# Hybrid transformer block: convolution and three attention branches, gated merge, feed-forward

A Trainium2 kernel in Tile, and a series of changes to it. Each change is traced through the code, then its result is given.

The kernel normalizes `x`, transposes it to `xT`, modulates it with the `ada` columns and splits it into `hH` and `hL`, which stay in SBUF for all input projections. Inside `mix`, `proj` accumulates 24 matmuls per half into a `pmm` tile, and the results go through `stp` tiles to DRAM scratch. Three attention sections (top-k with `score`, cumulative, differential) and a 31-tap convolution read that scratch back and write `o_s`, with scores in `pss` and transposes and value sums in `ptt`. A merge with sigmoid gates, an output projection and a feed-forward part with `up` and `down` follow after `mix` closes. Tile places all semaphores, so what orders the work is data dependence and the slot counts of the pools.

## The inputs

The reference program's inputs, by name, type and shape:

~~~text
x: float32 [1, 1024, 1024]
c: float32 [1, 1024]
positions: int32 [1, 1024]
ada_w: float32 [1, 1024, 6144]
ada_b: float32 [1, 6144]
mix_pre_g: float32 [1, 1024]
mix_post_g: float32 [1, 1024]
ffn_pre_g: float32 [1, 1024]
ffn_post_g: float32 [1, 1024]
w_in: float32 [1, 1024, 6824]
conv_a_w: float32 [1, 31, 256]
conv_a_b: float32 [1, 256]
conv_a_ln_g: float32 [1, 256]
conv_a_ln_b: float32 [1, 256]
lam_q1: float32 [1, 32]
lam_k1: float32 [1, 32]
lam_q2: float32 [1, 32]
lam_k2: float32 [1, 32]
diff_subln_g: float32 [1, 64]
w_branch: float32 [1, 4, 256, 1024]
w_out: float32 [1, 1024, 1024]
w_up: float32 [1, 1024, 5632]
ffn_conv_w: float32 [1, 3, 5632]
ffn_conv_b: float32 [1, 5632]
w_down: float32 [1, 2816, 1024]
~~~

## The kernel

This version passes the check below. Parts that the changes do not touch are left out, as marked.

~~~python
import math
from contextlib import ExitStack
import numpy as np
import concourse.bass as bass
import concourse.tile as tile
from concourse import mybir
from concourse._compat import with_exitstack
F32 = mybir.dt.float32
F32R = mybir.dt.float32r
BF = mybir.dt.bfloat16
I32 = mybir.dt.int32
U16 = mybir.dt.uint16
AF = mybir.ActivationFunctionType
OP = mybir.AluOpType
AX = mybir.AxisListType
PSUM = bass.MemoryType.PSUM
DRAM = bass.MemoryType.DRAM
S = 1024
D = 1024
P = 128
NK = D // P
NT = S // P
DFF = 2816
NF = DFF // P
EPS = 1e-6
TOPK = 256
NEG = -1.0e30
O_UA, O_QB, O_KB, O_VB = 0, 512, 768, 1024
O_QC, O_KC, O_VC = 1280, 1536, 1792
O_QD, O_KD, O_VD, O_QI, O_KI, O_WI, O_G = 2048, 2304, 2368, 2432, 2688, 2720, 2728
def _halves(base, heads, hd):
    h = hd // 2
    lo = [base + j * hd + i for j in range(heads) for i in range(h)]
    return lo + [v + h for v in lo]
# ... lines 35 to 55 left out
W_TILES = _w_in_tiles()
W_INDEX = {(n, i): j for j, (n, i, _) in enumerate(W_TILES)}
NW = len(W_TILES)
ADA_BLOCKS = []
# ... lines 60 to 66 left out
PK = {}
def _pk(name, n, _c=[0]):
    PK[name] = (_c[0], n)
    _c[0] += n
    return _c[0]
for _n, _w in (("c", 8), ("adab", 32), ("g1", 8), ("g2", 8), ("caw", 62), ("cab", 2),
               ("lng", 2), ("lnb", 2), ("sub", 1), ("fw", 132), ("fb", 44), ("lam", 128),
               ("inv16", 1), ("inv32", 1), ("sgn", 1), ("nb", 6), ("dn", 6)):
    PKN = _pk(_n, _w)
TWO_PI = 2.0 * math.pi
# ... lines 77 to 79 left out
MAGIC = 12582912.0
@with_exitstack
def tile_hybrid_block(ctx, tc, x, pos, ada, pk, cst, rows, w_in, w_br, w_out, w_up, w_dn, out):
    nc = tc.nc
    V, G, A, PE = nc.vector, nc.gpsimd, nc.scalar, nc.tensor
    def dma(o, i):
        return nc.sync.dma_start(o, i)
    fix = ctx.enter_context(tc.tile_pool(name="fix", bufs=1))
    dram = ctx.enter_context(tc.tile_pool(name="dram", bufs=1, space=DRAM))
    pkt = fix.tile([P, PKN], F32, name="pkt")
    dma(pkt, pk)
    def pc(name, a=0, b=None):
        o, n = PK[name]
        return pkt[:, o + a:o + (n if b is None else b)]
    ctile = fix.tile([P, 4 * P], F32, name="ctile")
    ident = ctile[:, 0:P]
    blk64 = ctile[:, 3 * P:4 * P]
    identb = fix.tile([P, P], BF, name="identb")
    maskb = fix.tile([P, P], BF, name="maskb")
    maskc = fix.tile([P, P], BF, name="maskc")
    ones = fix.tile([P, P], F32, name="ones")
    V.memset(ones, 1.0)
    zcol = fix.tile([P, 4], F32, name="zcol")
# ... lines 103 to 107 left out
    A1 = fix.tile([P, NK], F32, name="A1")
    B1 = fix.tile([P, NK], F32, name="B1")
    A2 = fix.tile([P, NK], F32, name="A2")
    B2 = fix.tile([P, NK], F32, name="B2")
    neglam = fix.tile([P, 1], F32, name="neglam")
    qk_s = dram.tile([14, 2 * P, S], F32, name="qk_s")
    v_s = dram.tile([5, P, S], F32, name="v_s")
    ua_s = dram.tile([4, P, S], F32, name="ua_s")
    sg_s = dram.tile([32, P, S], F32, name="sg_s")
    o_s = dram.tile([8, P, S], F32, name="o_s")
    x1_s = dram.tile([NT, P, D], F32, name="x1_s")
    QK = {}
    def qkslot(n, i):
        if (n, i) not in QK:
            QK[(n, i)] = len(QK)
        return QK[(n, i)]
    def dap(t, off, ap):
        return bass.AP(tensor=t.tensor, offset=t.offset + off, ap=ap)
    wp = ctx.enter_context(tc.tile_pool(name="wp", bufs=4))
    wr = ctx.enter_context(tc.tile_pool(name="wr", bufs=2))
    mdp = ctx.enter_context(tc.tile_pool(name="mdp", bufs=2))
    def split_w(src, pool=None):
        pool = pool or wp
        raw = wr.tile([P, D], F32, name="wraw", tag="w")
        dma(raw, src)
        hi = pool.tile([P, D], F32R, name="whi", tag="w")
        lo = pool.tile([P, D], F32R, name="wlo", tag="w")
        A.copy(hi, raw)
        G.tensor_tensor(out=lo, in0=raw, in1=hi.bitcast(F32), op=OP.subtract)
        return hi, lo
    cst_c = fix.tile([P, 8, 32], F32, name="cst_c")
    V.memset(cst_c, 0.0)
    cact = fix.tile([P, 8], F32, name="cact")
    def ada_chunk(m, pool_ps, tag):
        ps = pool_ps.tile([P, 512], F32, name="adaps", tag=tag)
        for g in range(4):
            pt = wr.tile([P, D], F32, name="adaw", tag="w")
            dma(pt, ada[m, g])
            for r in range(2):
                PE.matmul(ps[32 * g:32 * g + 32], cst_c[:, 2 * g + r, :], pt[:, r * 512:r * 512 + 512],
                          start=(r == 0), stop=(r == 1), tile_position=(0, 32 * g))
        return ps
    def mod_cols(m, Adst, Bdst, gname, pool_ps, tag, stp, stag="st"):
        ps = ada_chunk(m, pool_ps, tag)
        e = stp.tile([P, 512], F32, name="adae", tag=stag)
        A.copy(e, ps)
        cp = pool_ps.tile([P, 512], F32, name="adac", tag=tag)
        for b in range(4):
            PE.matmul(cp[:, b:b + 1], e[:, b * P:(b + 1) * P], ones[:, 0:1], start=True, stop=True)
        mm = m % 4
        md = mdp.tile([P, 4], F32, name="md", tag="md")
        V.tensor_tensor(out=md, in0=cp[:, 0:4], in1=pc("adab", 4 * m, 4 * m + 4), op=OP.add)
        V.scalar_tensor_tensor(out=Adst[:, 2 * mm:2 * mm + 2], in0=md[:, 0:4:2], scalar=1.0,
                               in1=pc(gname, 2 * mm, 2 * mm + 2), op0=OP.add, op1=OP.mult)
        V.tensor_copy(Bdst[:, 2 * mm:2 * mm + 2], md[:, 1:4:2])
    def gate_row(gi, dst, pool, tag, pps, ptag):
        gb = pool.tile([P, D], F32, name="gb", tag=tag)
        dma(gb, dap(rows, (2 + gi) * D, [[0, P], [1, D]]))
        for hf in range(2):
            cs = slice(hf * 512, hf * 512 + 512)
            ps = ada_chunk(8 + 2 * gi + hf, pps, ptag)
            e = pool.tile([P, 512], F32, name="adae2", tag=tag)
            A.copy(e, ps)
            bc = pps.tile([P, 512], F32, name="gbc", tag=ptag)
            PE.matmul(bc, ones, e, start=True, stop=True)
            V.tensor_tensor(out=gb[:, cs], in0=gb[:, cs], in1=bc, op=OP.add)
        gp = pool.tile([P, D], F32, name="gp", tag=tag)
        dma(gp, dap(rows, gi * D, [[0, P], [1, D]]))
        V.tensor_tensor(out=dst, in0=gb, in1=gp, op=OP.mult)
    def rstd_of(ss, sm):
        V.tensor_scalar(out=sm[:, 1:2], in0=ss, scalar1=1.0 / D, scalar2=EPS, op0=OP.mult, op1=OP.add)
        A.activation(sm[:, 2:3], sm[:, 1:2], AF.Sqrt)
        V.reciprocal(sm[:, 3:4], sm[:, 2:3])
        V.tensor_tensor(out=sm[:, 4:5], in0=sm[:, 3:4], in1=sm[:, 3:4], op=OP.mult)
        V.tensor_tensor(out=sm[:, 4:5], in0=sm[:, 4:5], in1=sm[:, 1:2], op=OP.mult)
        V.tensor_scalar(out=sm[:, 4:5], in0=sm[:, 4:5], scalar1=-0.5, scalar2=1.5, op0=OP.mult, op1=OP.add)
        V.tensor_tensor(out=sm[:, 3:4], in0=sm[:, 3:4], in1=sm[:, 4:5], op=OP.mult)
    with ExitStack() as mix:
        hp = mix.enter_context(tc.tile_pool(name="hp", bufs=1))
        stp = mix.enter_context(tc.tile_pool(name="stp", bufs=6))
        pmm = mix.enter_context(tc.tile_pool(name="pmm", bufs=2, space=PSUM))
        pss = mix.enter_context(tc.tile_pool(name="pss", bufs=2, space=PSUM))
        ptt = mix.enter_context(tc.tile_pool(name="ptt", bufs=2, space=PSUM))
        hH = hp.tile([P, NK, S], F32R, name="hH")
        hL = hp.tile([P, NK, S], F32R, name="hL")
        tabctx = ExitStack()
        tabp = tabctx.enter_context(tc.tile_pool(name="tabp", bufs=1))
        tabs = {}
        with tc.tile_pool(name="xp", bufs=4) as xp, tc.tile_pool(name="xtp", bufs=1) as xtp:
            xT = xtp.tile([P, NK, S], F32, name="xT")
            ss = xtp.tile([P, NT], F32, name="ss")
            rs = xtp.tile([P, NT], F32, name="rs")
            xts = []
            for t in range(NT):
                xt = xp.tile([P, D], F32, name="xt", tag="xt")
                dma(xt, x[t * P:(t + 1) * P, :])
                if t == 0:
# ... lines 205 to 208 left out
                    A.activation(cact, pc("c"), AF.Silu)
                    V.tensor_copy(cst_c[:, :, 0], cact)
                junk = stp.tile([P, D], F32, name="junk", tag="st")
                A.activation(junk, xt, AF.Square, accum_out=ss[:, t:t + 1])
# ... lines 213 to 217 left out
                for j0 in (0, 4):
                    pt = ptt.tile([P, 4, P], F32, name="xtr", tag="t")
                    for j in range(4):
                        PE.transpose(pt[:, j, :], xt[:, (j0 + j) * P:(j0 + j + 1) * P], ident)
                    dst = xT[:, j0:j0 + 4, t * P:(t + 1) * P]
                    if j0:
                        A.copy(dst, pt)
                    else:
                        V.tensor_copy(dst, pt)
            posi = stp.tile([P, S], I32, name="posi", tag="st")
            dma(posi, dap(pos, 0, [[0, P], [1, S]]))
            posf = stp.tile([P, S], F32, name="posf", tag="st")
            V.tensor_copy(posf, posi)
            for kind in ("inv16", "inv32"):
                ang = stp.tile([P, S], F32, name="ang", tag="st")
                V.tensor_scalar(out=ang, in0=posf, scalar1=pc(kind), scalar2=None, op0=OP.mult)
                kk = stp.tile([P, S], F32, name="kk", tag="st")
# ... lines 235 to 242 left out
                sn = tabp.tile([P, S], F32, name="sin" + kind)
                cs = tabp.tile([P, S], F32, name="cos" + kind)
# ... lines 245 to 248 left out
            for m in range(4):
                mod_cols(m, A1, B1, "g1", pmm, "mm", stp)
                for j in (2 * m, 2 * m + 1):
                    V.tensor_scalar(out=xT[:, j, :], in0=xT[:, j, :], scalar1=A1[:, j:j + 1],
                                    scalar2=B1[:, j:j + 1], op0=OP.mult, op1=OP.add)
                    A.copy(hH[:, j, :], xT[:, j, :])
                    V.tensor_tensor(out=hL[:, j, :], in0=xT[:, j, :], in1=hH[:, j, :].bitcast(F32),
                                    op=OP.subtract)
        lamt = fix.tile([P, 32], F32, name="lamt")
        lams = fix.tile([P, 2], F32, name="lams")
# ... lines 259 to 266 left out
        def proj(name, i, consume):
            hi, lo = split_w(w_in[W_INDEX[(name, i)]])
            for hf in range(2):
                ps = pmm.tile([P, 512], F32, name="mm", tag="mm")
                n = 0
                cs = slice(hf * 512, hf * 512 + 512)
                for k in range(NK):
                    ks = slice(k * P, (k + 1) * P)
                    for a, b in ((hi, hH), (hi, hL), (lo, hH)):
                        PE.matmul(ps, a[:, ks], b[:, k, cs], start=(n == 0), stop=(n == 3 * NK - 1))
                        n += 1
                consume(hf, cs, ps)
        def store_hl(name, i, hi, lo, nh, rows_, halves):
            base = qkslot(name, i) * 2 * P * S
            for pcx, tl in ((0, hi), (1, lo)):
                tb = tl.bitcast(F32)
                if halves:
                    h = rows_ // 2
                    for f in range(2):
                        dma(dap(qk_s, base + (pcx * rows_ + f * h) * S,
                                [[2 * rows_ * S, nh], [S, h], [1, S]]),
                            tb[f * nh * h:(f + 1) * nh * h])
                else:
                    dma(dap(qk_s, base + pcx * rows_ * S, [[2 * rows_ * S, nh], [S, rows_], [1, S]]), tb)
        def rope_tile(name, i, kind, nh, hd, scale=None):
            cs_t, sn_t = tabs[kind]
            r = stp.tile([P, S], F32, name="r", tag="st")
            sw = stp.tile([P, S], F32, name="sw", tag="st")
            hi = stp.tile([P, S], F32R, name="rhi", tag="st")
            lo = stp.tile([P, S], F32R, name="rlo", tag="st")
            def consume(hf, cs, ps):
                A.copy(sw[0:64, cs], ps[64:128])
                A.copy(sw[64:128, cs], ps[0:64])
                V.tensor_tensor(out=r[:, cs], in0=ps, in1=cs_t[:, cs], op=OP.mult)
                V.tensor_tensor(out=sw[:, cs], in0=sw[:, cs], in1=sn_t[:, cs], op=OP.mult)
                V.tensor_tensor(out=r[:, cs], in0=r[:, cs], in1=sw[:, cs], op=OP.add)
                if scale is not None:
                    V.tensor_scalar(out=r[:, cs], in0=r[:, cs], scalar1=scale, scalar2=None, op0=OP.mult)
                A.copy(hi[:, cs], r[:, cs])
                V.tensor_tensor(out=lo[:, cs], in0=r[:, cs], in1=hi[:, cs].bitcast(F32), op=OP.subtract)
            proj(name, i, consume)
            store_hl(name, i, hi, lo, nh, hd, True)
        wiT = hp.tile([P, NT, 8], F32, name="wiT")
        vd = hp.tile([P, NT, 64], F32, name="vd")
        def small_tile(name, kind, extra):
            cs_t, sn_t = tabs[kind]
            r = stp.tile([P, S], F32, name="r", tag="st")
            sw = stp.tile([P, S], F32, name="sw", tag="st")
            hi = stp.tile([P, S], F32R, name="rhi", tag="st")
            lo = stp.tile([P, S], F32R, name="rlo", tag="st")
            def consume(hf, cs, ps):
                A.copy(sw[0:32, cs], ps[32:64])
                A.copy(sw[32:64, cs], ps[0:32])
                A.copy(sw[64:128, cs], ps[64:128])
                V.tensor_tensor(out=r[0:64, cs], in0=ps[0:64], in1=cs_t[0:64, cs], op=OP.mult)
                if extra is not None:
                    A.copy(r[64:96, cs], ps[0:32])
                V.tensor_tensor(out=sw[0:64, cs], in0=sw[0:64, cs], in1=sn_t[0:64, cs], op=OP.mult)
                V.tensor_tensor(out=r[0:32, cs], in0=r[0:32, cs], in1=sw[0:32, cs], op=OP.add)
                V.tensor_tensor(out=r[32:64, cs], in0=r[32:64, cs], in1=sw[32:64, cs], op=OP.subtract)
                A.copy(hi[0:64, cs], r[0:64, cs])
                V.tensor_tensor(out=lo[0:64, cs], in0=r[0:64, cs], in1=hi[0:64, cs].bitcast(F32),
                                op=OP.subtract)
# ... lines 330 to 339 left out
        pw = ptt.tile([P, NT, 32], F32, name="pw", tag="t")
# ... lines 341 to 347 left out
        pw = ptt.tile([P, NT, 64], F32, name="pw", tag="t")
# ... lines 349 to 353 left out
        NB = NT - 2
# ... lines 355 to 357 left out
        NTOT = off[-1]
        def scores(ps, n, stacks, msk):
            for c0 in range(0, n, 512):
                c1 = min(n, c0 + 512)
                last = msk is not None and c1 == n
                for si, (a, b) in enumerate(stacks):
                    PE.matmul(ps[:, c0:c1], a, b[:, c0:c1], start=(si == 0),
                              stop=(si == len(stacks) - 1 and not last))
                if last:
                    PE.matmul(ps[:, n - P:n], identb, msk, start=False, stop=True)
        def transposes(src, t, dst, engs):
            for g0 in range(0, t + 1, 4):
                g1 = min(t + 1, g0 + 4)
                ps = ptt.tile([P, 4, P], F32, name="tr", tag="t")
                for g in range(g0, g1):
                    PE.transpose(ps[:, g - g0, :], src[:, g * P:(g + 1) * P], ident)
                e = engs[(g0 // 4) % len(engs)]
                if e is A:
                    A.copy(dst[:, g0:g1, :], ps[:, 0:g1 - g0, :])
                else:
                    e.tensor_copy(dst[:, g0:g1, :], ps[:, 0:g1 - g0, :])
        def attend(av, t, vals, aTs):
            for kt in range(t + 1):
                for hh in range(2):
                    PE.matmul(av[64 * hh:64 * hh + 64, :], vals[hh](kt), aTs[hh][:, kt, :],
                              start=(kt == 0), stop=(kt == t), tile_position=(0, 64 * hh))
        with tc.tile_pool(name="scp", bufs=1) as scp:
            score = scp.tile([P, NTOT], F32, name="score")
            sct = lambda t: score[:, off[t - 2]:off[t - 1]]
            with tc.tile_pool(name="iqk", bufs=4) as iqk, tc.tile_pool(name="itm", bufs=3) as itm:
                kis = iqk.tile([P, S], F32R, name="kis", tag="qk")
# ... lines 389 to 392 left out
                for h in range(8):
                    qs = iqk.tile([P, S], F32R, name="qis", tag="qk")
                    b0 = (qkslot("qi", h // 4) * 2 * P + (h % 4) * 64) * S
                    dma(qs.bitcast(F32), dap(qk_s, b0, [[0, 2], [S, 64], [1, S]]))
                    for t in range(2, NT):
                        n = (t + 1) * P
                        ps = pss.tile([P, S], F32, name="sc", tag="s")
                        scores(ps, n, [(qs[:, t * P:(t + 1) * P], kis)], None)
                        tmp = itm.tile([P, S], F32, name="rl", tag="rl")
                        A.activation(tmp[:, :n], ps[:, :n], AF.Relu, scale=32.0 ** -0.5)
                        if h == 0:
                            V.tensor_scalar(out=sct(t), in0=tmp[:, :n], scalar1=wiT[:, t, h:h + 1], scalar2=None,
                                            op0=OP.mult)
                        else:
                            V.scalar_tensor_tensor(out=sct(t), in0=tmp[:, :n], scalar=wiT[:, t, h:h + 1],
                                                   in1=sct(t), op0=OP.mult, op1=OP.add)
            for t in range(2, NT):
# ... lines 410 to 415 left out
            def plain_tile(name, i, dst, func=AF.Copy):
                o = stp.tile([P, S], F32, name="pl", tag="st")
                def consume(hf, cs, ps):
                    A.activation(o[:, cs], ps, func)
                proj(name, i, consume)
                dma(dst, o)
            def hl_tile(name, i, scale):
                hi = stp.tile([P, S], F32R, name="chi", tag="st")
                lo = stp.tile([P, S], F32R, name="clo", tag="st")
                def consume(hf, cs, ps):
                    A.activation(hi[:, cs], ps, AF.Copy, scale=scale)
                    V.scalar_tensor_tensor(out=lo[:, cs], in0=ps, scalar=scale, in1=hi[:, cs].bitcast(F32),
                                           op0=OP.mult, op1=OP.subtract)
                proj(name, i, consume)
                store_hl(name, i, hi, lo, 2, 64, False)
            for i in range(2):
                hl_tile("qc", i, 0.125)
                hl_tile("kc", i, 1.0)
            for i in range(2):
                plain_tile("vc", i, v_s[i])
            for i in range(2):
                plain_tile("vb", i, v_s[2 + i])
            for i in range(4):
                plain_tile("ua", i, ua_s[i])
            with tc.tile_pool(name="rad", bufs=1) as rad, tc.tile_pool(name="radj", bufs=2) as radj:
                key = rad.tile([P, NTOT], BF, name="key")
                keyt = lambda t: key[:, off[t - 2]:off[t - 1]]
                cnt = rad.tile([P, NB], F32, name="cnt")
                ge = rad.tile([P, NB], F32, name="ge")
                sg_ = rad.tile([P, NB], F32, name="sg_")
                kreq = rad.tile([P, NB], F32, name="kreq")
                Tb = rad.tile([P, NB], I32, name="Tb")
                cand = rad.tile([P, NB], I32, name="cand")
                acc = rad.tile([P, NB], I32, name="acc")
                T2 = rad.tile([P, NB], F32, name="T2")
                cf = rad.tile([P, NB], F32, name="cf")
                Tx = rad.tile([P, NB], F32, name="Tx")
                def count(dst, src, t, scal, op):
                    j = radj.tile([P, S], BF, name="junkb", tag="j")
                    n = (t + 1) * P
                    V.tensor_scalar(out=j[:, :n], in0=src, scalar1=scal, scalar2=None, op0=op, op1=OP.add,
                                    accum_out=dst[:, t - 2:t - 1])
                    return j
                for t in range(2, NT):
# ... lines 460 to 476 left out
                for t in range(2, NT):
                    count(cnt, keyt(t), t, Tb.bitcast(F32)[:, t - 2:t - 1], OP.is_gt)
                    e = radj.tile([P, S], BF, name="eqb", tag="j")
# ... lines 480 to 496 left out
                for t in range(2, NT):
                    n = (t + 1) * P
                    tx = Tx[:, t - 2:t - 1]
                    g_ = count(cnt, sct(t), t, tx, OP.is_gt)
                    V.tensor_scalar(out=keyt(t), in0=sct(t), scalar1=tx, scalar2=None, op0=OP.is_equal)
                    V.tensor_tensor_scan(out=sct(t), data0=ones[:, 0:1].to_broadcast([P, n]), data1=keyt(t),
                                         initial=cnt[:, t - 2:t - 1], op0=OP.mult, op1=OP.add)
                    V.scalar_tensor_tensor(out=keyt(t), in0=sct(t), scalar=float(TOPK), in1=keyt(t),
                                           op0=OP.is_le, op1=OP.mult)
                    V.tensor_tensor(out=keyt(t), in0=keyt(t), in1=g_[:, :n], op=OP.add)
                    V.tensor_scalar(out=sct(t), in0=keyt(t), scalar1=1.0, scalar2=-NEG, op0=OP.subtract,
                                    op1=OP.mult)
            with tc.tile_pool(name="dqk", bufs=5) as dqk, tc.tile_pool(name="dp", bufs=4) as dp, \
                    tc.tile_pool(name="da", bufs=2) as da, tc.tile_pool(name="ds", bufs=8) as dsm:
                kds = dqk.tile([P, S], F32R, name="kds", tag="qk")
                b0 = qkslot("kdvd", 0) * 2 * P * S
                dma(kds.bitcast(F32), dap(qk_s, b0, [[S, P], [1, S]]))
                for pr in range(2):
                    qs = []
                    for hh in range(2):
                        for pcx in range(2):
                            q = dqk.tile([P, S], F32R, name="qds", tag="qk")
                            b0 = (qkslot("qd", pr) * 2 * P + hh * P + pcx * 64) * S
                            dma(q.bitcast(F32), dap(qk_s, b0, [[0, 2], [S, 64], [1, S]]))
                            qs.append(q)
                    oT = stp.tile([P, S], F32, name="oT", tag="st")
                    for t in range(NT):
# ... lines 524 to 526 left out
                        for hh in range(2):
                            ps = pss.tile([P, S], F32, name="sc", tag="s")
                            st2 = [(qs[2 * hh][:, tb], kds), (qs[2 * hh + 1][:, tb], kds)]
                            p_ = dp.tile([P, S], F32, name="pd", tag="p")
                            sm = dsm.tile([P, 4], F32, name="sm", tag="sm")
                            if t >= 2:
                                scores(ps, n, st2, None)
                                V.tensor_tensor_reduce(out=p_[:, :n], in0=ps[:, :n], in1=sct(t), scale=1.0,
                                                       scalar=-3.0e38, op0=OP.add, op1=OP.max,
                                                       accum_out=sm[:, 0:1])
                                src = p_
                            else:
                                scores(ps, n, st2, maskb)
                                V.reduce_max(sm[:, 0:1], ps[:, :n], axis=AX.X)
                                src = ps
                            V.tensor_scalar(out=sm[:, 1:2], in0=sm[:, 0:1], scalar1=-1.0, scalar2=None, op0=OP.mult)
                            A.activation(p_[:, :n], src[:, :n], AF.Exp, bias=sm[:, 1:2], accum_out=sm[:, 2:3])
                            V.reciprocal(sm[:, 3:4], sm[:, 2:3])
                            V.tensor_scalar(out=p_[:, :n], in0=p_[:, :n], scalar1=sm[:, 3:4], scalar2=None,
                                            op0=OP.mult)
                            aT = da.tile([P, NT, P], F32, name="aT", tag="aT")
                            transposes(p_, t, aT, (A,))
                            aTs.append(aT)
                        av = ptt.tile([P, P], F32, name="av", tag="t")
                        vf = lambda kt: vd[:, kt, :]
# ... lines 552 to 555 left out
        def load_v(pool, base):
            v = pool.tile([P, NT, 256], F32, name="vtok", tag="v")
            for i in range(2):
                vt = stp.tile([P, S], F32, name="vt", tag="st")
                dma(vt, v_s[base + i])
                for g0 in (0, 4):
                    ps = ptt.tile([P, 4, P], F32, name="tr", tag="t")
                    for g in range(4):
                        PE.transpose(ps[:, g, :], vt[:, (g0 + g) * P:(g0 + g + 1) * P], ident)
                    V.tensor_copy(v[:, g0:g0 + 4, i * P:(i + 1) * P], ps)
            return v
        with tc.tile_pool(name="cqk", bufs=6) as cqk, tc.tile_pool(name="cv", bufs=1) as cv, \
                tc.tile_pool(name="cp", bufs=6) as cp, tc.tile_pool(name="ca", bufs=4) as ca:
            vv = load_v(cv, 0)
            for pr in range(2):
                ks, qs = [], []
                for hh in range(2):
                    k = cqk.tile([P, S], F32R, name="kcs", tag="qk")
                    b0 = (qkslot("kc", pr) * 2 * P + hh * P) * S
                    dma(k.bitcast(F32), dap(qk_s, b0, [[S, P], [1, S]]))
                    ks.append(k)
                    for pcx in range(2):
                        q = cqk.tile([P, S], F32R, name="qcs", tag="qk")
                        b0 = (qkslot("qc", pr) * 2 * P + hh * P + pcx * 64) * S
                        dma(q.bitcast(F32), dap(qk_s, b0, [[0, 2], [S, 64], [1, S]]))
                        qs.append(q)
                oT = stp.tile([P, S], F32, name="oT", tag="st")
                for t in range(NT):
# ... lines 584 to 586 left out
                    for hh in range(2):
                        ps = pss.tile([P, S], F32, name="sc", tag="s")
                        scores(ps, n, [(qs[2 * hh][:, tb], ks[hh]), (qs[2 * hh + 1][:, tb], ks[hh])], maskc)
                        l_ = cp.tile([P, S], F32, name="l_", tag="p")
                        r_ = cp.tile([P, S], F32, name="r_", tag="p")
# ... lines 592 to 594 left out
                        V.scalar_tensor_tensor(out=l_[:, :n], in0=ps[:, :n], scalar=0.0, in1=l_[:, :n],
                                               op0=OP.max, op1=OP.add)
                        V.tensor_tensor_scan(out=r_[:, n - 1::-1] if n == S else r_[:, :n][:, ::-1],
                                             data0=ones[:, 0:1].to_broadcast([P, n]),
                                             data1=l_[:, :n][:, ::-1], initial=0.0, op0=OP.mult, op1=OP.add)
                        V.tensor_tensor(out=r_[:, :n], in0=ps[:, :n], in1=r_[:, :n], op=OP.subtract)
                        A.activation(r_[:, :n], r_[:, :n], AF.Exp)
                        aT = ca.tile([P, NT, P], F32, name="aT", tag="aT")
                        transposes(r_, t, aT, (V, A))
                        aTs.append(aT)
                    av = ptt.tile([P, P], F32, name="av", tag="t")
                    vfs = [lambda kt, c=(2 * pr + hh) * 64: vv[:, kt, c:c + 64] for hh in range(2)]
# ... lines 607 to 609 left out
        with tc.tile_pool(name="bqk", bufs=8) as bqk, tc.tile_pool(name="bv", bufs=1) as bv, \
                tc.tile_pool(name="bp", bufs=6) as bp, tc.tile_pool(name="ba", bufs=3) as ba, \
                tc.tile_pool(name="bs", bufs=8) as bsm:
            vv = load_v(bv, 2)
            for pr in range(2):
                st = {}
                for hh in range(2):
                    for m in range(2):
                        mp = 4 * pr + 2 * hh + m
                        for nm in ("qb", "kb"):
                            tl = bqk.tile([P, S], F32R, name=nm + "s", tag="qk")
                            b0 = (qkslot(nm, mp // 4) * 2 * P + (mp % 4) * 64) * S
                            if nm == "qb":
                                dma(tl.bitcast(F32), dap(qk_s, b0, [[0, 2], [S, 64], [1, S]]))
                            else:
                                for pcx in range(2):
                                    dma(tl.bitcast(F32)[64 * pcx:64 * pcx + 64],
                                        dap(qk_s, b0 + pcx * 32 * S, [[0, 2], [S, 32], [1, S]]))
                            st[hh, m, nm] = tl
                oT = stp.tile([P, S], F32, name="oT", tag="st")
                for t in range(NT):
# ... lines 631 to 633 left out
                    for hh in range(2):
                        sm = bsm.tile([P, 8], F32, name="smb", tag="sm")
                        pp = []
                        for m in range(2):
                            ps = pss.tile([P, S], F32, name="sc", tag="s")
                            scores(ps, n, [(st[hh, m, "qb"][:, tb], st[hh, m, "kb"])], maskb)
                            p_ = bp.tile([P, S], F32, name="pb", tag="p")
# ... lines 641 to 652 left out
                        aT = ba.tile([P, NT, P], F32, name="aT", tag="aT")
                        transposes(pp[0], t, aT, (A, V))
                        aTs.append(aT)
                    av = ptt.tile([P, P], F32, name="av", tag="t")
                    vfs = [lambda kt, c=(2 * pr + hh) * 64: vv[:, kt, c:c + 64] for hh in range(2)]
                    attend(av, t, vfs, aTs)
                    A.copy(oT[:, tb], av)
                sq = bp.tile([P, S], F32, name="sq", tag="p")
                A.activation(sq, oT, AF.Square)
                for hf in range(2):
                    cs = slice(hf * 512, hf * 512 + 512)
                    ms = ptt.tile([P, 512], F32, name="ms", tag="t")
                    PE.matmul(ms, blk64, sq[:, cs], start=True, stop=True)
                    A.activation(sq[:, cs], ms, AF.Sqrt, bias=epsc)
                V.reciprocal(sq, sq)
# ... lines 668 to 670 left out
        with tc.tile_pool(name="cc", bufs=1) as cc:
            hcs = []
            for i in range(2):
                a_ = stp.tile([P, S], F32, name="ua", tag="st")
                g_ = stp.tile([P, S], F32, name="ug", tag="st")
                dma(a_, ua_s[i])
                dma(g_, ua_s[2 + i])
                A.activation(g_, g_, AF.Sigmoid)
                hpad = cc.tile([P, 30 + S], F32, name=f"hpad{i}")
                V.memset(hpad[:, 0:30], 0.0)
                E = V if i == 0 else G
                E.tensor_tensor(out=hpad[:, 30:], in0=a_, in1=g_, op=OP.mult)
                hc = cc.tile([P, S], F32, name=f"hc{i}")
                w = lambda k: pc("caw", 31 * i + k, 31 * i + k + 1)
                E.tensor_scalar(out=hc, in0=hpad[:, 0:S], scalar1=w(0), scalar2=pc("cab", i, i + 1),
                                op0=OP.mult, op1=OP.add)
                tmp = cc.tile([P, S], F32, name=f"ctmp{i}")
                for k in range(1, 31):
                    if i == 0:
                        V.scalar_tensor_tensor(out=hc, in0=hpad[:, k:k + S], scalar=w(k), in1=hc,
                                               op0=OP.mult, op1=OP.add)
                    else:
                        G.tensor_scalar(out=tmp, in0=hpad[:, k:k + S], scalar1=w(k), scalar2=zcol[:, 3:4],
                                        op0=OP.mult, op1=OP.add)
                        G.tensor_tensor(out=hc, in0=hc, in1=tmp, op=OP.add)
                hcs.append(hc)
            rst = cc.tile([P, S], F32, name="rst")
            sqs = [cc.tile([P, S], F32, name=f"lsq{i}") for i in range(2)]
            for hf in range(2):
                cs = slice(hf * 512, hf * 512 + 512)
                mu = ptt.tile([P, 512], F32, name="mu", tag="t")
                for i in range(2):
                    PE.matmul(mu, ones, hcs[i][:, cs], start=(i == 0), stop=(i == 1))
                for i in range(2):
                    V.scalar_tensor_tensor(out=hcs[i][:, cs], in0=mu, scalar=-1.0 / 256, in1=hcs[i][:, cs],
                                           op0=OP.mult, op1=OP.add)
                    A.activation(sqs[i][:, cs], hcs[i][:, cs], AF.Square)
                va = ptt.tile([P, 512], F32, name="va", tag="t")
                for i in range(2):
                    PE.matmul(va, ones, sqs[i][:, cs], start=(i == 0), stop=(i == 1))
                A.activation(rst[:, cs], va, AF.Sqrt, bias=epsc, scale=1.0 / 256)
            V.reciprocal(rst, rst)
            for i in range(2):
                V.tensor_tensor(out=hcs[i], in0=hcs[i], in1=rst, op=OP.mult)
                oa = stp.tile([P, S], F32, name="oa", tag="st")
                A.activation(oa, hcs[i], AF.Silu, bias=pc("lnb", i, i + 1), scale=pc("lng", i, i + 1))
                dma(o_s[i], oa)
        for i in range(32):
            plain_tile("g", i, sg_s[i], AF.Sigmoid)
    with tc.tile_pool(name="big", bufs=32) as big:
        h2H = [None] * 16
        h2L = [None] * 16
        with tc.tile_pool(name="mg", bufs=16) as mgp, tc.tile_pool(name="wo", bufs=8) as wop, tc.tile_pool(name="tmp", bufs=9) as tmp, \
                tc.tile_pool(name="gpool", bufs=1) as gpool, \
                tc.tile_pool(name="sms", bufs=8) as sms, \
                tc.tile_pool(name="pm", bufs=4, space=PSUM) as pm, \
                tc.tile_pool(name="pt2", bufs=2, space=PSUM) as pt2:
            accs = [[big.tile([P, 512], F32, name="macc", tag="b") for _ in range(2)] for _ in range(NK)]
            for bi, br in enumerate((3, 2, 1, 0)):
                oh, ol, wh, wl = [], [], [], []
                for k in range(2):
                    raw = tmp.tile([P, S], F32, name="oraw", tag="t")
                    dma(raw, o_s[2 * br + k])
                    for hf in range(2):
                        cs = slice(hf * 512, hf * 512 + 512)
                        hi = big.tile([P, 512], F32R, name="ohi", tag="b")
                        lo = big.tile([P, 512], F32R, name="olo", tag="b")
                        A.copy(hi, raw[:, cs])
                        V.tensor_tensor(out=lo, in0=raw[:, cs], in1=hi.bitcast(F32), op=OP.subtract)
                        oh.append(hi)
                        ol.append(lo)
                    a, b = split_w(w_br[2 * br + k])
                    wh.append(a)
                    wl.append(b)
                for c in range(NK):
                    sg = tmp.tile([P, S], F32, name="sgl", tag="t")
                    dma(sg, sg_s[br * NK + c])
                    ccs = slice(c * P, (c + 1) * P)
                    for hf in range(2):
                        cs = slice(hf * 512, hf * 512 + 512)
                        ps = pm.tile([P, 512], F32, name="mm2", tag="mm")
# ... lines 752 to 761 left out
            for hf in range(2):
                for c in range(NK):
                    pool = mgp if hf else big
                    mH[c, hf] = pool.tile([P, 512], F32R, name="mhi", tag="b")
                    mL[c, hf] = pool.tile([P, 512], F32R, name="mlo", tag="b")
# ... lines 767 to 770 left out
            grow0 = gpool.tile([P, D], F32, name="grow0")
            gate_row(0, grow0, tmp, "t", pm, "mm")
            yh = []
            for hf in range(2):
# ... lines 775 to 777 left out
                for t in range(NT):
                    tb = slice(t * P, (t + 1) * P)
                    tl = slice((t % 4) * P, (t % 4 + 1) * P)
                    ps = pm.tile([P, 512], F32, name="yps", tag="mm")
# ... lines 782 to 787 left out
                    if hf == 0:
                        if t % 2 == 0:
                            yt = tmp.tile([P, 2, 512], F32, name="yt", tag="t")
# ... lines 791 to 793 left out
                    sm = sms.tile([P, 8], F32, name="sm2", tag="sm")
                    jk = tmp.tile([P, D], F32, name="jk", tag="t")
# ... lines 796 to 799 left out
                    xt = tmp.tile([P, D], F32, name="xt2", tag="t")
# ... lines 801 to 807 left out
                    sm2 = sms.tile([P, 8], F32, name="sm3", tag="sm")
# ... lines 809 to 812 left out
                    if t % 4 == 0:
                        for k in range(NK):
                            h2H[half * 8 + k] = big.tile([P, 512], F32R, name="h2h", tag="b")
                            h2L[half * 8 + k] = big.tile([P, 512], F32R, name="h2l", tag="b")
                    hf32 = tmp.tile([P, NK, P], F32, name="hf32", tag="t")
                    for j0 in (0, 4):
                        pt = pt2.tile([P, 4, P], F32, name="h2t", tag="t")
# ... lines 820 to 829 left out
        with tc.tile_pool(name="yac", bufs=1) as yac, tc.tile_pool(name="act", bufs=8) as actp, \
                tc.tile_pool(name="wd", bufs=4) as wdp, \
                tc.tile_pool(name="ut", bufs=6) as ut, tc.tile_pool(name="sme", bufs=8) as sme, \
                tc.tile_pool(name="pu", bufs=2, space=PSUM) as pu, \
                tc.tile_pool(name="pd", bufs=2, space=PSUM) as pd:
            ya = [yac.tile([P, D], F32, name=f"ya{t}") for t in range(NT)]
            GRP = 2
            groups = [list(range(g, min(NF, g + GRP))) for g in range(0, NF, GRP)]
            def up(j):
                us = []
                for v in range(2):
                    m = j + v * NF
                    hi, lo = split_w(w_up[m])
                    ps = pu.tile([P, S], F32, name="ups", tag="u")
# ... lines 844 to 851 left out
                    u = ut.tile([P, S], F32, name="u", tag="u")
# ... lines 853 to 861 left out
                hi = actp.tile([P, S], F32R, name="ah", tag="a")
                lo = actp.tile([P, S], F32R, name="al", tag="a")
# ... lines 864 to 866 left out
            def down(gi, acts):
                ws = [split_w(w_dn[j], wdp) for j in groups[gi]]
                last = gi == len(groups) - 1
                for t in range(NT):
                    tb = slice(t * P, (t + 1) * P)
                    ps = pd.tile([P, D], F32, name="dps", tag="d")
# ... lines 873 to 884 left out
                    if last:
                        sm = sme.tile([P, 8], F32, name="sm4", tag="sm")
                        jk = ut.tile([P, D], F32, name="jk2", tag="u")
                        A.activation(jk, ya[t], AF.Square, accum_out=sm[:, 0:1])
                        rstd_of(sm[:, 0:1], sm)
                        x1 = ut.tile([P, D], F32, name="x1l", tag="u")
# ... lines 891 to 895 left out
            grow1 = yac.tile([P, D], F32, name="grow1")
# ... lines 897 to 953 left out
def build(nc, arrays):
    import concourse.tile as _tile
    args = {n: nc.dram_tensor("in_" + n, a.shape, mybir.dt.from_np(a.dtype), kind="ExternalInput").ap()
            for n, a in arrays.items()}
    o = nc.dram_tensor("out_y", (S, D), F32, kind="ExternalOutput").ap()
    with _tile.TileContext(nc) as tc:
        r = tile_hybrid_block(tc, *args.values(), o)
    return r
def kernel(**inputs):
    import concourse.bacc as _bacc
    from concourse.bass_utils import run_bass_kernel_spmd as _run
    arrays = layout({n: np.asarray(a) for n, a in inputs.items()})
    nc = _bacc.Bacc("TRN2", target_bir_lowering=False, num_devices=1)
    build(nc, arrays)
    r = _run(nc, [{"in_" + n: a for n, a in arrays.items()}], core_ids=[0])
    return r.results[0]["out_y"].reshape(1, S, D)
~~~

## The check

Each version is built for the chip and then run in the instruction-level simulator with its race detector on. The run must end, and the outputs must be finite and agree with the reference within bounds. A version can fail by a data race (a PSUM bank conflict among them), a semaphore race, a deadlock, NaN or inf, wrong values, a read of memory that it has not written, or a refusal by the build. The simulator fills memory that was never written with NaN and refuses most reads of bytes that still belong to an earlier tile. Tile gives a tile its slot at its first write; tiles of one tag take their slots in the order in which the code first writes them, while other ready work may be reordered; a deadlock over slots is found when the kernel is built.

## Change 1, to the kernel above

~~~diff
--- before.py
+++ after.py
@@ -607,8 +607,8 @@
                     attend(av, t, vfs, aTs)
                     A.copy(oT[:, tb], av)
                 dma(o_s[4 + pr], oT)
-        with tc.tile_pool(name="bqk", bufs=8) as bqk, tc.tile_pool(name="bv", bufs=1) as bv, \
-                tc.tile_pool(name="bp", bufs=6) as bp, tc.tile_pool(name="ba", bufs=3) as ba, \
+        with tc.tile_pool(name="bqk", bufs=6) as bqk, tc.tile_pool(name="bv", bufs=1) as bv, \
+                tc.tile_pool(name="bp", bufs=4) as bp, tc.tile_pool(name="ba", bufs=3) as ba, \
                 tc.tile_pool(name="bs", bufs=8) as bsm:
             vv = load_v(bv, 2)
             for pr in range(2):
~~~

The change lowers the slot count of `bqk` from eight to six and that of `bp` from six to four in the third attention section. Two things are to be checked: whether all the `qk` tiles that `st` keeps for the `t` loop of one `pr` can hold slots of `bqk` at once, and whether the slots of `bp` cover the `p_` and `sq` tiles alive together.

For one `pr` the loops over `hh`, `m` and `nm` make 2 × 2 × 2 = 8 tiles with `tag="qk"`, and `st[hh, m, nm] = tl` keeps all of them. The line `scores(ps, n, [(st[hh, m, "qb"][:, tb], st[hh, m, "kb"])], maskb)` reads each one at every `t` from 0 to 7. In code order the pairs (0,0), (0,1) and (1,0) fill six slots. The seventh tile, `qb` of (1,1), needs one of these released, and no release comes before that tile's `scores` at `t = 7`.

Each such matmul writes a `ps` with tag `s` of `pss`. Tiles of one tag are first written in code order, so the `ps` of `t = 0`, (1,1) stands ahead of every `ps` of `t = 1`. Its first write reads the seventh `qk` tile. The seventh tile waits for `t = 7`, `t = 7` waits behind `t = 0`, and `t = 0` waits for the seventh tile.

`bp` takes two `p_` per `hh`, four per `t`, and `sq` only after the `t` loop; the circle closes in `bqk` before that.

Verdict: it deadlocks.

Result: the version deadlocked.

~~~text
DeadlockException: Deadlock detected!
Tile mm_6150 (needed by I-6151, InstMatmult from kernel.py::276) is waiting for a slot of tag 'mm' (without tag= or offset=, a tile's tag is its name) of pool 'pmm' (bufs=2); all of that tag's slots are held by mm_6090, mm_6116.
Tile whi_6266 (needed by I-6268, InstTensorCopy from kernel.py::135) is waiting for a slot of tag 'w' of pool 'wp' (bufs=4); all of that tag's slots are held by whi_6146, whi_6206, wlo_6147, wlo_6207.
Tile wraw_6384 (needed by I-6385, InstDMACopy from kernel.py::86) is waiting for a slot of tag 'w' of pool 'wr' (bufs=2); all of that tag's slots are held by wraw_6264, wraw_6324.
[cut]
~~~

## Change 2, to the kernel above

~~~diff
--- before.py
+++ after.py
@@ -185,6 +185,7 @@
     with ExitStack() as mix:
         hp = mix.enter_context(tc.tile_pool(name="hp", bufs=1))
         stp = mix.enter_context(tc.tile_pool(name="stp", bufs=6))
+        gtp = mix.enter_context(tc.tile_pool(name="gtp", bufs=2))
         pmm = mix.enter_context(tc.tile_pool(name="pmm", bufs=2, space=PSUM))
         pss = mix.enter_context(tc.tile_pool(name="pss", bufs=2, space=PSUM))
         ptt = mix.enter_context(tc.tile_pool(name="ptt", bufs=2, space=PSUM))
@@ -413,8 +414,8 @@
                 rope_tile("qb", i, "inv16", 4, 32)
             for i in range(2):
                 rope_tile("kb", i, "inv16", 4, 32)
-            def plain_tile(name, i, dst, func=AF.Copy):
-                o = stp.tile([P, S], F32, name="pl", tag="st")
+            def plain_tile(name, i, dst, func=AF.Copy, pool=None):
+                o = (pool or stp).tile([P, S], F32, name="pl", tag="st")
                 def consume(hf, cs, ps):
                     A.activation(o[:, cs], ps, func)
                 proj(name, i, consume)
@@ -671,8 +672,8 @@
         with tc.tile_pool(name="cc", bufs=1) as cc:
             hcs = []
             for i in range(2):
-                a_ = stp.tile([P, S], F32, name="ua", tag="st")
-                g_ = stp.tile([P, S], F32, name="ug", tag="st")
+                a_ = cc.tile([P, S], F32, name=f"ua{i}")
+                g_ = cc.tile([P, S], F32, name=f"ug{i}")
                 dma(a_, ua_s[i])
                 dma(g_, ua_s[2 + i])
                 A.activation(g_, g_, AF.Sigmoid)
@@ -684,7 +685,7 @@
                 w = lambda k: pc("caw", 31 * i + k, 31 * i + k + 1)
                 E.tensor_scalar(out=hc, in0=hpad[:, 0:S], scalar1=w(0), scalar2=pc("cab", i, i + 1),
                                 op0=OP.mult, op1=OP.add)
-                tmp = cc.tile([P, S], F32, name=f"ctmp{i}")
+                tmp = cc.tile([P, S], F32, name="ctmp") if i else None
                 for k in range(1, 31):
                     if i == 0:
                         V.scalar_tensor_tensor(out=hc, in0=hpad[:, k:k + S], scalar=w(k), in1=hc,
@@ -716,7 +717,7 @@
                 A.activation(oa, hcs[i], AF.Silu, bias=pc("lnb", i, i + 1), scale=pc("lng", i, i + 1))
                 dma(o_s[i], oa)
         for i in range(32):
-            plain_tile("g", i, sg_s[i], AF.Sigmoid)
+            plain_tile("g", i, sg_s[i], AF.Sigmoid, gtp)
     with tc.tile_pool(name="big", bufs=32) as big:
         h2H = [None] * 16
         h2L = [None] * 16
~~~

The change adds a two-slot pool `gtp` for the `g` output tiles, moves the `ua` and `ug` tiles from `stp` to `cc`, and allocates `ctmp` only for the second half. Two things are to be checked: whether each tile of the one-slot pool `cc` has a slot when first written, and whether `gtp`, open throughout `mix`, fits in SBUF beside the pools of each attention section.

`cc` now makes `ua0`, `ug0`, `hpad0`, `hc0`, `ua1`, `ug1`, `hpad1`, `hc1`, `ctmp`, `rst`, `lsq0` and `lsq1`. A tile without `tag=` has its name as tag, so each of the twelve has a slot of its own and waits for the slot of no other. For `i == 0`, `tmp` is `None`, but that branch issues only `V.scalar_tensor_tensor` on `hc`; the two `G` lines that name `tmp` belong to `i == 1`.

`gtp` takes 2 × 4,096 = 8,192 bytes per partition. The printed tiles of `fix`, `wp`, `wr`, `mdp`, `hp` and `stp` take 123,584, so 131,776 stay open. The `dqk` section adds `tabp` 16,384, `score` 16,896, `dqk` 20,480, `dp` 16,384, `da` 8,192 and `ds` 256, which makes 210,368. The Trainium skill's page "SBUF — State Buffer" leaves about 208 KiB, 212,992 bytes. Once `tabctx.close()` has removed `tabp`, the `cqk` section reaches 205,504, the `bqk` section 209,856 and `cc` 181,184. Every section fits, and each `g` tile leaves its slot after `dma(dst, o)`.

Verdict: it passes the check.

Result: the version passed the check.

## Change 3, to the kernel above

~~~diff
--- before.py
+++ after.py
@@ -138,17 +138,22 @@
     cst_c = fix.tile([P, 8, 32], F32, name="cst_c")
     V.memset(cst_c, 0.0)
     cact = fix.tile([P, 8], F32, name="cact")
-    def ada_chunk(m, pool_ps, tag):
+    def ada_chunk(m, pool_ps, tag, wr):
         ps = pool_ps.tile([P, 512], F32, name="adaps", tag=tag)
-        for g in range(4):
-            pt = wr.tile([P, D], F32, name="adaw", tag="w")
-            dma(pt, ada[m, g])
+        for g0 in (0, 2):
+            pts = []
+            for g in (g0, g0 + 1):
+                pt = wr.tile([P, D], F32, name="adaw", tag="w")
+                dma(pt, ada[m, g])
+                pts.append(pt)
             for r in range(2):
-                PE.matmul(ps[32 * g:32 * g + 32], cst_c[:, 2 * g + r, :], pt[:, r * 512:r * 512 + 512],
-                          start=(r == 0), stop=(r == 1), tile_position=(0, 32 * g))
+                for g in (g0, g0 + 1):
+                    PE.matmul(ps[32 * g:32 * g + 32], cst_c[:, 2 * g + r, :],
+                              pts[g - g0][:, r * 512:r * 512 + 512],
+                              start=(r == 0), stop=(r == 1), tile_position=(0, 32 * g))
         return ps
-    def mod_cols(m, Adst, Bdst, gname, pool_ps, tag, stp, stag="st"):
-        ps = ada_chunk(m, pool_ps, tag)
+    def mod_cols(m, Adst, Bdst, gname, pool_ps, tag, stp, stag="st", wpool=None):
+        ps = ada_chunk(m, pool_ps, tag, wpool or wr)
         e = stp.tile([P, 512], F32, name="adae", tag=stag)
         A.copy(e, ps)
         cp = pool_ps.tile([P, 512], F32, name="adac", tag=tag)
@@ -165,7 +170,7 @@
         dma(gb, dap(rows, (2 + gi) * D, [[0, P], [1, D]]))
         for hf in range(2):
             cs = slice(hf * 512, hf * 512 + 512)
-            ps = ada_chunk(8 + 2 * gi + hf, pps, ptag)
+            ps = ada_chunk(8 + 2 * gi + hf, pps, ptag, wr)
             e = pool.tile([P, 512], F32, name="adae2", tag=tag)
             A.copy(e, ps)
             bc = pps.tile([P, 512], F32, name="gbc", tag=ptag)
@@ -185,6 +190,7 @@
     with ExitStack() as mix:
         hp = mix.enter_context(tc.tile_pool(name="hp", bufs=1))
         stp = mix.enter_context(tc.tile_pool(name="stp", bufs=6))
+        gtp = mix.enter_context(tc.tile_pool(name="gtp", bufs=3))
         pmm = mix.enter_context(tc.tile_pool(name="pmm", bufs=2, space=PSUM))
         pss = mix.enter_context(tc.tile_pool(name="pss", bufs=2, space=PSUM))
         ptt = mix.enter_context(tc.tile_pool(name="ptt", bufs=2, space=PSUM))
@@ -193,7 +199,8 @@
         tabctx = ExitStack()
         tabp = tabctx.enter_context(tc.tile_pool(name="tabp", bufs=1))
         tabs = {}
-        with tc.tile_pool(name="xp", bufs=4) as xp, tc.tile_pool(name="xtp", bufs=1) as xtp:
+        with tc.tile_pool(name="xp", bufs=3) as xp, tc.tile_pool(name="xtp", bufs=1) as xtp, \
+                tc.tile_pool(name="adp", bufs=4) as adp:
             xT = xtp.tile([P, NK, S], F32, name="xT")
             ss = xtp.tile([P, NT], F32, name="ss")
             rs = xtp.tile([P, NT], F32, name="rs")
@@ -247,7 +254,7 @@
                 A.activation(cs, cs, AF.Sin, bias=halfpi, scale=-1.0)
                 tabs[kind] = (cs, sn)
             for m in range(4):
-                mod_cols(m, A1, B1, "g1", pmm, "mm", stp)
+                mod_cols(m, A1, B1, "g1", pmm, "mm", stp, wpool=adp)
                 for j in (2 * m, 2 * m + 1):
                     V.tensor_scalar(out=xT[:, j, :], in0=xT[:, j, :], scalar1=A1[:, j:j + 1],
                                     scalar2=B1[:, j:j + 1], op0=OP.mult, op1=OP.add)
@@ -413,8 +420,8 @@
                 rope_tile("qb", i, "inv16", 4, 32)
             for i in range(2):
                 rope_tile("kb", i, "inv16", 4, 32)
-            def plain_tile(name, i, dst, func=AF.Copy):
-                o = stp.tile([P, S], F32, name="pl", tag="st")
+            def plain_tile(name, i, dst, func=AF.Copy, pool=None):
+                o = (pool or stp).tile([P, S], F32, name="pl", tag="st")
                 def consume(hf, cs, ps):
                     A.activation(o[:, cs], ps, func)
                 proj(name, i, consume)
@@ -436,7 +443,7 @@
             for i in range(2):
                 plain_tile("vb", i, v_s[2 + i])
             for i in range(4):
-                plain_tile("ua", i, ua_s[i])
+                plain_tile("ua", i, ua_s[i], AF.Sigmoid if i >= 2 else AF.Copy)
             with tc.tile_pool(name="rad", bufs=1) as rad, tc.tile_pool(name="radj", bufs=2) as radj:
                 key = rad.tile([P, NTOT], BF, name="key")
                 keyt = lambda t: key[:, off[t - 2]:off[t - 1]]
@@ -508,6 +515,7 @@
                                     op1=OP.mult)
             with tc.tile_pool(name="dqk", bufs=5) as dqk, tc.tile_pool(name="dp", bufs=4) as dp, \
                     tc.tile_pool(name="da", bufs=2) as da, tc.tile_pool(name="ds", bufs=8) as dsm:
+                tc.keep_in_program_order(A.preload_act_table_set("natural_log_exp_and_others"))
                 kds = dqk.tile([P, S], F32R, name="kds", tag="qk")
                 b0 = qkslot("kdvd", 0) * 2 * P * S
                 dma(kds.bitcast(F32), dap(qk_s, b0, [[S, P], [1, S]]))
@@ -553,6 +561,8 @@
                         A.copy(oT[:, tb], av)
                     dma(o_s[6 + pr], oT)
         tabctx.close()
+        cc = mix.enter_context(tc.tile_pool(name="cc", bufs=1))
+        hpads = [cc.tile([P, 30 + S], F32, name=f"hpad{i}") for i in range(2)]
         def load_v(pool, base):
             v = pool.tile([P, NT, 256], F32, name="vtok", tag="v")
             for i in range(2):
@@ -565,7 +575,7 @@
                     V.tensor_copy(v[:, g0:g0 + 4, i * P:(i + 1) * P], ps)
             return v
         with tc.tile_pool(name="cqk", bufs=6) as cqk, tc.tile_pool(name="cv", bufs=1) as cv, \
-                tc.tile_pool(name="cp", bufs=6) as cp, tc.tile_pool(name="ca", bufs=4) as ca:
+                tc.tile_pool(name="cp", bufs=4) as cp, tc.tile_pool(name="ca", bufs=3) as ca:
             vv = load_v(cv, 0)
             for pr in range(2):
                 ks, qs = [], []
~~~

The change loads `ada` pieces in pairs, adds pools `gtp`, `adp` and an earlier `cc`, shrinks `xp`, `cp` and `ca`, preloads an activation table set, and applies Sigmoid in two `ua` projections. Two things are to be checked: whether all pools open together fit in SBUF in each section, and whether the gate half of `ua_s` passes through Sigmoid exactly once before `hpad` is formed.

`plain_tile("g", i, sg_s[i], AF.Sigmoid)` passes no pool, so no tile comes from `gtp` and it holds no slot. With `tabp` open, `mix` and the outer pools hold 139,968 bytes per partition of printed tiles; `xp` 12,288, `xtp` 32,832 and `adp` 16,384 make 201,472. Without `tabp`, the early `cc` (8,448) and the `bqk` section (78,080) make 210,112. Both are under the usable space of about 208 KiB, so space is sufficient.

`plain_tile("ua", i, ua_s[i], AF.Sigmoid if i >= 2 else AF.Copy)` now stores σ(u) in `ua_s[2]` and `ua_s[3]`. The convolution section loads exactly these with `dma(g_, ua_s[2 + i])`, and its line `A.activation(g_, g_, AF.Sigmoid)` still stands. The gate that `E.tensor_tensor(out=hpad[:, 30:], in0=a_, in1=g_, op=OP.mult)` reads is therefore σ(σ(u)).

As σ(u) lies between 0 and 1, the second pass lies between 0.5 and 0.731. For u = −4 the gate is 0.504 where 0.018 belongs. Both halves carry this through the 31 taps into `o_s[0]` and `o_s[1]`, and the merge spreads it over the output.

Verdict: it gives wrong values.

Result: the version gave wrong values.

~~~text
output 0 (1, 1024, 1024): relative error 2.510e-01 (under 2e-2 is asked for); farthest at (0, 166, 359): -4.326547145843506 for 1.0057119131088257
~~~

## Change 4, to the kernel above

~~~diff
--- before.py
+++ after.py
@@ -139,12 +139,15 @@
     V.memset(cst_c, 0.0)
     cact = fix.tile([P, 8], F32, name="cact")
     def ada_chunk(m, pool_ps, tag):
+        pieces = []
+        for g in range(4):
+            pt = wp.tile([P, 2, 512], F32, name="adaw", tag="w")
+            dma(pt.rearrange("p a b -> p (a b)"), ada[m, g])
+            pieces.append(pt)
         ps = pool_ps.tile([P, 512], F32, name="adaps", tag=tag)
-        for g in range(4):
-            pt = wr.tile([P, D], F32, name="adaw", tag="w")
-            dma(pt, ada[m, g])
-            for r in range(2):
-                PE.matmul(ps[32 * g:32 * g + 32], cst_c[:, 2 * g + r, :], pt[:, r * 512:r * 512 + 512],
+        for r in range(2):
+            for g in range(4):
+                PE.matmul(ps[32 * g:32 * g + 32], cst_c[:, 2 * g + r, :], pieces[g][:, r, :],
                           start=(r == 0), stop=(r == 1), tile_position=(0, 32 * g))
         return ps
     def mod_cols(m, Adst, Bdst, gname, pool_ps, tag, stp, stag="st"):
~~~

The change makes `ada_chunk` load all four pieces into `wp` before its matmuls and runs the matmuls with `r` outermost and `g` inside. Two things are to be checked: whether each `start` at `r == 0` leaves the sums of the other strips of `ps` intact, and whether the four `adaw` tiles can hold slots of `wp` together wherever `ada_chunk` is called.

`cst_c[:, 2 * g + r, :]` has 32 columns, so the matmul for `g` writes partitions `32 * g` to `32 * g + 31` of `ps`, exactly one quadrant; 512 F32 columns are one 2 KiB bank. Four matmuls start at `r == 0`, then four add at `r == 1`. By the Trainium skill's page "PSUM — Partial Sum Buffer", a starting matmul clears written-bits of its bank only in the quadrants it writes. Each start thus spares the other three strips, and each `r == 1` matmul finds its own bits set. `pieces[g][:, r, :]` is the same 512 columns as before the reshaping.

An `adaw` of [P, 2, 512] F32 is 4,096 bytes, the size of `whi`, and `wp` has four slots for the four pieces. Inside a call no other `wp` tile is written. In `for m in range(4):` the next pieces wait only for the eight matmuls of the previous `m`. `gate_row(0, grow0, tmp, "t", pm, "mm")` follows the `bi` loop, whose four `w_br` tiles in `wh` and `wl` are rebuilt per `bi`. No printed caller keeps a `wp` tile to read after its call, so every wait there points to earlier code and no circle forms.

Verdict: it passes the check.

Result: the version passed the check.

## Change 5, to the kernel above

~~~diff
--- before.py
+++ after.py
@@ -553,6 +553,8 @@
                         A.copy(oT[:, tb], av)
                     dma(o_s[6 + pr], oT)
         tabctx.close()
+        cc = mix.enter_context(tc.tile_pool(name="cc", bufs=1))
+        hpads = [cc.tile([P, 30 + S], F32, name=f"hpad{i}") for i in range(2)]
         def load_v(pool, base):
             v = pool.tile([P, NT, 256], F32, name="vtok", tag="v")
             for i in range(2):
@@ -565,7 +567,7 @@
                     V.tensor_copy(v[:, g0:g0 + 4, i * P:(i + 1) * P], ps)
             return v
         with tc.tile_pool(name="cqk", bufs=6) as cqk, tc.tile_pool(name="cv", bufs=1) as cv, \
-                tc.tile_pool(name="cp", bufs=6) as cp, tc.tile_pool(name="ca", bufs=4) as ca:
+                tc.tile_pool(name="cp", bufs=4) as cp, tc.tile_pool(name="ca", bufs=3) as ca:
             vv = load_v(cv, 0)
             for pr in range(2):
                 ks, qs = [], []
~~~

The change opens a pool `cc` with two `hpads` tiles before the second attention section and lowers `cp` to four slots and `ca` to three. Two things are to be checked: whether the slots of `cp` and `ca` cover the `l_`, `r_` and `aT` tiles alive together, and whether the early `cc` and its `hpads` can stand beside every pool opened later in `mix`.

Each `t` of the second section makes one `l_` and one `r_` per `hh`, four tiles for the four slots of `cp`. The scan, through `data1=l_[:, :n][:, ::-1]`, is the last reader of `l_`, and `transposes(r_, t, aT, (V, A))` is the last reader of `r_`; both stand in the same `hh`. A new tile's slot therefore needs at most the work of the `t` before it to be done. `aT` is made twice per `t`, and `attend(av, t, vfs, aTs)` reads both, which leaves one spare of three. The second `aT` of `t + 1` waits for `attend` of `t`, whose `av` precedes all `ptt` tiles of `t + 1`.

The early `cc` has two tags of 4,224 padded bytes, 8,448 in all. It opens after `tabctx.close()`, beside 123,584 bytes of printed tiles. The `cqk` section adds 61,440 for 193,472, and the `bqk` section adds 78,080 for 210,112. The Trainium skill's page "SBUF — State Buffer" leaves about 212,992.

The later `with` opens a second `cc` and rebinds the name, adding 37,120 for 169,152. `hpad` comes from that one; no line reads or writes `hpads`.

Verdict: it passes the check.

Result: the version passed the check.
